# A change to a kernel

A Trainium2 kernel in raw Bass. Each change is traced through the code before it is run; then its result is given, and at the end why.

## The inputs

From the reference program:

~~~python
D_MODEL = 1024
BATCH = 1
SEQ = 512
DEPTH = 2
N_MIXERS = 2
N_ATTN_LAYERS = (DEPTH + 1) // 2
N_POOL_LAYERS = DEPTH // 2
N_HEADS = 8
HEAD_DIM = D_MODEL // (2 * N_HEADS)
V_DIM = 2 * HEAD_DIM
QK_WIDTH = 2 * N_HEADS * HEAD_DIM
ROT_DIM = HEAD_DIM // 4
ROPE_THETA = 500000.0
Q_BLOCK = 128
SUBLN_EPS = 1e-5
POOL_WINDOWS = (2, 4, 8, 16)
N_POOL_GROUPS = len(POOL_WINDOWS)
POOL_GROUP_DIM = D_MODEL // N_POOL_GROUPS
N_GROUPS = 4
EXPERTS_PER_GROUP = 8
N_EXPERTS = N_GROUPS * EXPERTS_PER_GROUP
TOP_K = 2
D_EXPERT = D_MODEL // 2
MOE_BLOCK = 128
ROUTER_BIAS_SCALE = 0.01
DEEPNORM_ALPHA = (2 * DEPTH) ** 0.25
DEEPNORM_BETA = (8 * DEPTH) ** -0.25
LN_EPS = 1e-5
DEPTH_2 = 1
CHUNK = 64
ATT_HEADS = 8
HEAD_DIM_2 = 64
ATT_WIDTH = ATT_HEADS * HEAD_DIM_2
LRU_WIDTH = D_MODEL - ATT_WIDTH
LRU_BLOCKS = 8
LRU_BLOCK_DIM = LRU_WIDTH // LRU_BLOCKS
CONV_WIDTH = 4
LRU_C = 8.0
TOP_K_INNER = 2
D_EXPERT_2 = 256
RMS_EPS = 1e-6
IN_COLS = sum(IN_SIZES)
def setup_inputs(seed=0):
    out = dict(first_inputs(seed))
    for name, value in second_inputs(seed + 1).items():
        if name != "x":
            out[name + "_2"] = value
    return out
def setup_inputs(seed=0):
    import zlib
    import numpy as np
    out = dict(_drawn_inputs(seed))
    spreads = {}
    factors = {'pool_scale': 3.202,
     'moe_b_grp_router': 6.057,
     'moe_b_exp_router': 3.154,
     'b_a_2': 8.0,
     'b_x_2': 8.0,
     'b_group_2': 8.0,
     'b_inner_2': 4.156}
    for name, (base, spread) in spreads.items():
        noise = np.random.default_rng([zlib.crc32(name.encode()), seed]).standard_normal(out[name].shape)
        drawn = base * np.exp(spread * noise) if base else spread * noise
        out[name] = __import__('jax').numpy.asarray(drawn.astype(out[name].dtype))
    for name, factor in factors.items():
        out[name] = (out[name] * factor).astype(out[name].dtype)
    return out
~~~

## The kernel

This version passes the check below. Parts that the changes do not touch are left out, as marked.

~~~python
import concourse.bass as bass
from concourse import mybir
from contextlib import ExitStack
D = 1024
S = 512
P = 128
T = S // P
K = D // P
E = 32
NG = 4
BLK = 64
MAIN = 64
# ... lines 13 to 24 left out
def weight_plan(w):
# ... lines 26 to 31 left out
    def rows(name, ap, width):
        for n in range(width // 512):
            for kk in range(2):
                add(name, ap[512 * kk:512 * kk + 512, 512 * n:512 * n + 512].rearrange("(k p) n -> p k n", p=P))
    rows("v", w["qkv"][:, 2 * D:3 * D], D)
    for pair in range(4):
        cols("qk", w["qkv"], 256 * pair)
        cols("qk", w["qkv"], D + 256 * pair)
    rows("wo", w["wo"], D)
# ... lines 41 to 45 left out
    rows("pout", w["pout"], D)
# ... lines 47 to 57 left out
    rows("out2", w["out2"], D)
    first["moe2"] = len(units)
    return units, first
def program(nc, t):
# ... lines 62 to 74 left out
    y_rows = nc.dram_tensor("y_rows", (rows_, D), f32, kind="Internal").ap()
    with ExitStack() as c:
# ... lines 77 to 83 left out
        h = sb("h", [P, T, D])
        hT = sb("hT", [P, K, S])
        ring = [sb(f"ring{i}", [P, UW]) for i in range(UNITS)]
        work = sb("work", [P, 18432])
# ... lines 88 to 92 left out
        bank = [c.enter_context(nc.psum_tensor(f"bank{i}", [P, 512], f32)) for i in range(8)]
        lnp = work[:, 16384:18432]
        def wk(lo, n, parts=(0, P)):
            return work[parts[0]:parts[1], lo:lo + n]
# ... lines 97 to 124 left out
        class Steps:
            def __init__(self, name, buffers, used, base, first_row):
                self.slot, self.sel = sem(f"{name}_slot"), sem(f"{name}_sel")
                self.xt, self.xT, self.sg = sem(f"{name}_xt"), sem(f"{name}_xT"), sem(f"{name}_sg")
                self.hg, self.ht, self.hT = sem(f"{name}_hg"), sem(f"{name}_ht"), sem(f"{name}_hT")
# ... lines 130 to 133 left out
            def at_mixture(self, l):
                self.n0, self.x0, self.sel0 = E * l, (E + 2) * l, (E // 2 + 2) * l
# ... lines 136 to 142 left out
        class Mixture:
            def __init__(self, l):
                self.l, self.F, self.base = l, FDIM[l], first[f"moe{l}"]
                self.upb = 6 if self.F == 512 else 3
                self.ov_units = sem(f"ov{l}_units")
                self.ov = Steps(f"ov{l}", 1, sem(f"ov{l}_used"), 1, E)
            def main(self):
# ... lines 150 to 153 left out
        steps = Steps("main", 2, units_used, 0, 0)
# ... lines 155 to 161 left out
                self.lam_in, self.lam_ex, self.var = sem("at_lam_in"), sem("at_lam_ex"), sem("at_var")
                self.std = sem("at_std")
                self.ckp, self.ck = sem("at_ckp"), sem("at_ck")
        class Pooling:
            def __init__(self):
                self.u, self.p, self.g = sem("po_u"), sem("po_p"), sem("po_g")
                self.y = sem("po_y")
        class Second:
            def __init__(self):
                self.copied, self.conv, self.pairs = sem("b2_copied"), sem("b2_conv"), sem("b2_pairs")
                self.sp_in, self.sp_e, self.decay = sem("b2_sp_in"), sem("b2_sp_e"), sem("b2_decay")
                self.tau, self.m2, self.mult = sem("b2_tau"), sem("b2_m2"), sem("b2_mult")
                self.free, self.f, self.f_in = sem("b2_free"), sem("b2_f"), sem("b2_f_in")
                self.f_e, self.c, self.lruT = sem("b2_f_e"), sem("b2_c"), sem("b2_lruT")
        par, at, po, b2 = Parameters(), Attention(), Pooling(), Second()
        ln3_done = sem("ln3_done")
        norm_var, norm_std = sem("norm_var"), sem("norm_std")
        def waits(eng, step_sem):
            count = [0]
            def link(ins):
                count[0] += 1
                ins.then_inc(step_sem, 1)
                eng.wait_ge(step_sem, count[0])
            return link
        def wait_unit(eng, u):
            eng.wait_ge(unit_loaded[u % UNITS], 16 * (u // UNITS + 1))
        t_units = [u for n in ("qk", "pin", "rec", "gate", "q2", "k2")
                   for u in range(first[n], first[n] + {"qk": 8, "pin": 4}.get(n, 2))]
        b_halves = [first[n] + 2 * i for n, k in (("v", 2), ("wo", 2), ("pout", 2), ("v2", 1), ("out2", 2))
                    for i in range(k)]
        def wait_half(eng, u, half):
            if half:
                eng.wait_ge(units_used, u + 1)
            else:
                eng.wait_ge(half_unit, t_units.index(u) + 1)
        def wait_tile(eng, u, tt):
            if tt == T - 1:
                eng.wait_ge(units_used, u + 2)
            else:
                eng.wait_ge(tile_done, 3 * b_halves.index(u) + tt + 1)
        def over_blocks(eng, body):
            for s in range(TURN):
                body(0, s)
            with eng.Fori(1, E // TURN) as i:
                for s in range(TURN):
                    body(i, s)
        sel = [wk(512 * i, 512).rearrange("p (t n) -> p t n", t=T) for i in range(2)]
        xgT = [wk(1024 + 1024 * i, 1024).rearrange("p (k n) -> p k n", k=K) for i in range(2)]
        pos = wk(7572, T * (E + 4)).rearrange("p (t n) -> p t n", t=T)
        rowA = wk(7716, T * E).rearrange("p (t n) -> p t n", t=T)
        oslot = wk(7844, T)
        sg, hg = wk(3072, 512, (BLK, P)), wk(3584, 512, (BLK, P))
        hgT = wk(4096, 256)
        ysb = [wk(4352 + 512 * i, 512) for i in range(2)]
        wr = wk(5376, 288).rearrange("p (k n) -> p k n", k=K)
        rbias = wk(5664, 36)
        logit = wk(5700, 144).rearrange("p (t n) -> p t n", t=T)
        gpad = wk(5844, 32).rearrange("p (t n) -> p t n", t=T)
        g8 = wk(5876, 32).rearrange("p (t n) -> p t n", t=T)
        e8 = wk(5908, 32).rearrange("p (t n) -> p t n", t=T)
        emask = wk(5940, 128).rearrange("p (t n) -> p t n", t=T)
        em = wk(6068, 128).rearrange("p (t n) -> p t n", t=T)
        hot1 = wk(6196, 128).rearrange("p (t n) -> p t n", t=T)
        hot2 = wk(6324, 128).rearrange("p (t n) -> p t n", t=T)
        hots = wk(6452, 128).rearrange("p (t n) -> p t n", t=T)
        rank = wk(6580, 128).rearrange("p (t n) -> p t n", t=T)
        rowE = wk(6708, 128).rearrange("p (t n) -> p t n", t=T)
        nblk, ovend, ovdiff, zero32 = (wk(6836 + 32 * i, 32) for i in range(4))
        ovcmp = wk(6964, 512).rearrange("p (j n) -> p j n", j=16)
        def over_tiles(v, n):
            return v.unsqueeze(1).to_broadcast([P, T, n])
        def over_last(v, n):
            return v.unsqueeze(2).to_broadcast([P, v.shape[1], n])
        ovf = wk(7476, 17)
        tokf = wk(7500, 64)
# ... lines 237 to 243 stand in the diff
            return v.rearrange("p (q k) -> p q k", k=k)
        GU, DN, XT, HT, RT, CT = bank[0], bank[1], [bank[2], bank[6]], bank[3], bank[4], bank[5]
        v1 = wk(0, 4096).rearrange("p (t d) -> p t d", t=T)
        o1 = wk(4096, 4096).rearrange("p (t d) -> p t d", t=T)
        qT = [wk(8192 + 512 * i, 512) for i in range(4)]
        kT = [wk(10240 + 512 * i, 512) for i in range(4)]
        prob = [wk(12288 + 512 * i, 512) for i in range(2)]
        abuf = [wk(13312 + 512 * i, 512) for i in range(2)]
        aT = wk(14336, 512)
        raw = [wk(14848 + 512 * i, 512) for i in range(2)]
        rtmp = wk(15872, 512)
        ropec, ropes = wk(16384, 512), wk(16896, 512)
        subg = sm(0, 128)
        lamv = sm(128, 256).rearrange("p (a n) -> p a n", a=4)
        stats = sm(384, 12).rearrange("p (a n) -> p a n", a=2)
        mv = sm(396, 8).rearrange("p (t n) -> p t n", t=T)
        rstd = sm(404, 4)
        mx, negmax = sm(408, 2), sm(410, 2)
        rs, rr = sm(412, 2), sm(414, 2)
        lam = sm(416, 4)
        sumsq = sm(420, 32).rearrange("p (t n) -> p t n", t=T)
        orstd = sm(452, 32).rearrange("p (t n) -> p t n", t=T)
        rstd2 = sm(484, 4)
        ojunk = sb("ojunk", [P, P])[:, :]
        PAD = 16
        uT = wk(0, K * (S + PAD)).rearrange("p (k n) -> p k n", k=K)
        win = [wk(4224 + 1056 * i, 1056).rearrange("p (k n) -> p k n", k=2) for i in range(2)]
        pT = wk(6336, 4096).rearrange("p (k n) -> p k n", k=K)
        yT = wk(10432, 4096).rearrange("p (k n) -> p k n", k=K)
        pscale = sm(0, 8)
        def quad(lo):
            return wk(lo, 2048).rearrange("p (k n) -> p k n", k=4)
        bx, br, bi, bg, be = (quad(2048 * i) for i in range(5))
        q2T, k2T, v2 = quad(10240), quad(12288), quad(14336)
        fb = [wk(lo, 512, (0, 8)) for lo in (16384, 16896, 17920, 14336)]
        lg2, p2T = [wk(512 * i, 512) for i in range(3)], [wk(1536 + 512 * i, 512) for i in range(2)]
        p2, ckb = [wk(2560 + 512 * i, 512) for i in range(2)], [wk(3584 + 512 * i, 512) for i in range(2)]
        att2 = wk(4608, 2048).rearrange("p (t d) -> p t d", t=T)
        score2 = [bank[0], bank[1], bank[6]]
        negmax2 = sm(128, 3)
        wab = wk(17408, 512).rearrange("p (a c n) -> p a c n", a=2, c=4)
        convp = sm(0, 32)
        wf = sm(32, 64).rearrange("p (k n) -> p k n", k=K)
        bfg = sm(96, 1, (0, 8))
        spl = sm(100, 20)
        rs2, rr2 = sm(160, 4), sm(164, 4)
        taps = convp[:, 0:16].rearrange("p (w c) -> p w c", w=4)
        SERIES = 8
        R_REC, R_GATE, R_F, R_Q, R_LRU, R_K, R_V, R_END = 0, 4, 8, 9, 13, 21, 25, 29
        block = c.enter_context(nc.Block())
        @block.sync
        def _(sp):
            def load(u):
                if u >= UNITS:
                    sp.wait_ge(units_used, u - UNITS + 1)
                sp.dma_start(ring[u % UNITS][:, :], units[u]).then_inc(unit_loaded[u % UNITS], 16)
            def expert_units(m, l, e):
                gate, up, down = experts[l]
                if m.F == 512:
                    for kk in range(2):
                        for a in (gate, up):
                            yield a[e].rearrange("(p k) n -> p k n", p=P)[:, 4 * kk:4 * kk + 4, :]
                    for kk in range(2):
                        yield down[e].rearrange("(p k) n -> p k n", p=P)[:, 2 * kk:2 * kk + 2, :]
                else:
                    for a in (gate, up):
                        yield a[e].rearrange("(p k) n -> p k n", p=P)
                    yield down[e].rearrange("(p k) n -> p k n", p=P)
            def mixture(l):
                m = moe[l]
                def body(i, s):
                    for q, src in enumerate(expert_units(m, l, TURN * i + s)):
                        u = m.base + m.upb * s + q
                        sp.wait_ge(units_used, u - UNITS + 1 + TURN * m.upb * i)
# ... lines 318 to 361 left out
        def _(pe):
            def project_tokens(u, banks, half, th):
                v = ring[u % UNITS][:, :].rearrange("p (k n) -> p k n", k=K)
                for k in range(K):
                    mm = pe.matmul(banks[:, 256 * th:256 * th + 256], v[:, k, 128 * half:128 * half + 128],
                                   hT[:, k, 256 * th:256 * th + 256], start=(k == 0), stop=(k == K - 1))
                if th == 1:
                    mm.then_inc(units_used if half else half_unit, 1)
            def project_turned(name, src, u0):
                s = turns[name]
                def chunks(i0, th):
                    for i in range(i0, i0 + 2):
                        if th == 0:
                            wait_unit(pe, u0 + i)
                        for half in range(2):
                            project_tokens(u0 + i, bank[2 * i + half], half, th)
# ... lines 378 to 385 left out
            def project_t(u, banks, half, ks=range(K)):
                v = ring[u % UNITS][:, :].rearrange("p (k n) -> p k n", k=K)
                for k in ks:
                    mm = pe.matmul(banks[:, :], v[:, k, 128 * half:128 * half + 128], hT[:, k, :],
                                   start=(k == 0), stop=(k == K - 1))
                    if k == K - 1:
                        mm.then_inc(units_used if half else half_unit, 1)
            def project_b(u, operand, banks):
                for kk in range(2):
                    wait_unit(pe, u + kk)
                    v = ring[(u + kk) % UNITS][:, :].rearrange("p (k n) -> p k n", k=4)
                    for tt in range(T):
                        for k in range(4):
                            mm = pe.matmul(banks[tt][:, :], operand[:, 4 * kk + k, P * tt:P * tt + P], v[:, k, :],
                                           start=(kk + k == 0), stop=(kk + k == 4))
                        if tt == T - 1:
                            mm.then_inc(units_used, 1)
                        elif kk == 1:
                            mm.then_inc(tile_done, 1)
            def turn(name, src, chunks=K, tiles=range(T)):
                s = turns[name]
                for tt in tiles:
# ... lines 408 to 411 left out
                    for kk in range(chunks // 4):
                        for k in range(4):
                            mm = pe.transpose(bank[(2 * tt + kk) % 8][:, P * k:P * k + P],
                                              src[:, tt, P * (4 * kk + k):P * (4 * kk + k) + P], ident)
                        mm.then_inc(tiles_turned, 1)
            pe.wait_ge(const_loaded, 16)
            turn("x", h)
            pe.wait_ge(tiles_copied, turns["x"].copied_all)
            for n in range(2):
                project_b(first["v"] + 2 * n, hT, bank[4 * n:4 * n + 4])
            def chunk_unit(cc):
                pair, n = cc // 4, cc % 4
                return first["qk"] + 2 * pair + n // 2, n % 2
            def head_place(hh):
                return qT[hh % 4], kT[hh % 4]
            def scores(g):
                hh, qb = g // 4, g % 4
                if qb == 0:
                    pe.wait_ge(at.rope, 4 * (hh // 2) + 3 + hh % 2)
                q_, k_ = head_place(hh)
                for m in range(2):
                    rows = slice(64 * m, 64 * m + 64)
                    pe.matmul(bank[2 + 2 * (g % 2) + m][:, 0:P * (qb + 1)], q_[rows, P * qb:P * qb + P],
                              k_[rows, 0:P * (qb + 1)], start=True, stop=True).then_inc(at.sc, 1)
            def values(g):
                hh, qb = g // 4, g % 4
                pe.wait_ge(at.a, g + 1)
                for b in range(qb + 1):
                    mm = pe.transpose(bank[6][:, P * b:P * b + P], abuf[g % 2][:, P * b:P * b + P], ident)
                mm.then_inc(at.at, 1)
                pe.wait_ge(at.aT, g + 1)
                for b in range(qb + 1):
                    mm = pe.matmul(bank[7][:, 0:P], aT[:, P * b:P * b + P], v1[:, b, P * hh:P * hh + P],
                                   start=(b == 0), stop=(b == qb))
                mm.then_inc(at.av, 1)
            def permute(cc):
                pe.wait_ge(at.raw, cc + 1)
                pe.matmul(bank[cc % 2][:, :], rope_p, raw[cc % 2], start=True, stop=True).then_inc(at.perm, 1)
            pe.wait_ge(at.v, 2 * T)
            for step in range(5 * 8):
                pair, st = step // 8, step % 8
                if pair < 4:
                    cc = 4 * pair + st // 2
                    u, half = chunk_unit(cc)
                    if st % 2 == 0:
                        if cc >= 2:
                            pe.wait_ge(at.rope, cc - 1)
                        wait_unit(pe, u)
                    project_t(u, bank[cc % 2], half, range(4 * (st % 2), 4 * (st % 2) + 4))
                if pair >= 1:
                    scores(step - 8)
                if st % 2 == 0 and 1 <= 4 * pair + st // 2 <= 16:
                    permute(4 * pair + st // 2 - 1)
                if step > 8:
                    values(step - 9)
            values(31)
            turn("o1", o1)
            pe.wait_ge(tiles_copied, turns["o1"].copied_all)
            for n in range(2):
                project_b(first["wo"] + 2 * n, hT, bank[4 * n:4 * n + 4])
            turn("mix0", hn)
            def mixture(l, before, src):
                m = moe[l]
                main = m.main()
                F, half_f = m.F, m.F // 128
                pe.wait_ge(tiles_copied, turns[before].copied_all)
                pe.wait_ge(routing.router_loaded, 64 * l + (64 if l < 2 else 112))
                for tt in range(T):
                    for k in range(K):
                        mm = pe.matmul(RT[:, 36 * tt:36 * tt + 36], hT[:, k, P * tt:P * tt + P], wr[:, k, :],
                                       start=(k == 0), stop=(k == K - 1))
                mm.then_inc(routing.logits, 1)
                pe.wait_ge(routing.onehots, l + 1)
                for tt in range(T):
                    for t0 in range(tt + 1):
                        mm = pe.matmul(CT[:, 32 * tt:32 * tt + 32], tri if t0 == tt else ones, hots[:, t0, :],
                                       start=(t0 == 0), stop=(t0 == tt))
                for t0 in range(T):
                    mm = pe.matmul(CT[:, 128:160], ones, hots[:, t0, :], start=(t0 == 0), stop=(t0 == T - 1))
                mm.then_inc(routing.ranks, 1)
                def turn_block(k, out, rows, eye):
# ... lines 493 to 505 stand in the diff
                        for kk in range(2):
                            need(2 * kk)
                            need(2 * kk + 1)
                            for k in range(4):
                                for a in range(2):
                                    v = unit(2 * kk + a).rearrange("p (k n) -> p k n", k=4)
                                    mm = pe.matmul(GU[BLK * a:BLK * a + BLK, :], xT_[:, 4 * kk + k, :], v[:, k, :],
                                                   start=(kk + k == 0), stop=(kk + k == 4))
                            mm.then_inc(b.used, 2)
                    else:
                        need(0)
                        need(1)
                        for k in range(K):
                            for a in range(2):
                                v = unit(a).rearrange("p (k n) -> p k n", k=K)
                                mm = pe.matmul(GU[BLK * a:BLK * a + BLK, 0:F], xT_[:, k, :], v[:, k, :],
# ... lines 522 to 532 stand in the diff
                        need(m.upb - F // 256 + kk)
                        v = unit(m.upb - F // 256 + kk).rearrange("p (k n) -> p k n", k=2)
                        for k in range(2):
                            for n in range(2):
                                mm = pe.matmul(DN[BLK * n:BLK * n + BLK, :], hT_[:, 2 * kk + k, :],
                                               v[:, k, 512 * n:512 * n + 512],
                                               start=(kk + k == 0), stop=(2 * kk + k == half_f - 1))
                        mm.then_inc(b.used, 1)
                pe.wait_ge(main.sel, main.sel0 + 1)
                turn_rows(main, 0, 0, P)
                turn_rows(main, 0, 1, P)
                def body(i, s):
                    pair, of_pair = s // 2, s % 2
                    def unit(q):
                        return ring[(m.base + m.upb * s + q) % UNITS][:, :]
# ... lines 548 to 557 stand in the diff
                pe.wait_ge(routing.indices, m.l + 1)
                count = pe.value_load(ovi[0:1, 16:17], min_val=0, max_val=OVF)
                with pe.If(count > 0):
                    with pe.Fori(0, count) as j:
                        pe.wait_ge(m.ov.sel, j + 1)
                        turn_rows(m.ov, 0, 0, BLK)
                        turn_rows(m.ov, 0, 1, BLK)
                        expert(m.ov, j, xgT[0][:, :, 0:BLK], 2 * j + 2, lambda q: ring[(m.base + q) % UNITS][:, :],
                               lambda q: pe.wait_ge(m.ov_units, 16 * m.upb * j + 16 * m.upb), None)
            mixture(0, "mix0", hn)
            project_turned("ffn0", h, first["pin"])
            u = first["pgrp"]
            wait_unit(pe, u)
            v = ring[u % UNITS][:, :].rearrange("p (k n) -> p k n", k=K)
            for g in range(4):
                pe.wait_ge(po.p, g + 1)
                for half in range(2):
                    for k in range(2):
                        mm = pe.matmul(bank[2 * g + half][:, :], v[:, 2 * g + k, P * half:P * half + P],
                                       pT[:, 2 * g + k, :], start=(k == 0), stop=(k == 1))
                    if g < 3 or half == 0:
                        mm.then_inc(po.g, 1)
            mm.then_inc(units_used, 1)
            pe.wait_ge(po.y, K)
            for n in range(2):
                project_b(first["pout"] + 2 * n, yT, bank[4 * n:4 * n + 4])
            turn("mix1", hn)
            mixture(1, "mix1", hn)
            project_turned("rms0", hn, first["rec"])
            def bank_of(r):
                if r >= 8:
                    pe.wait_ge(b2.copied, r - 7)
                return bank[r % 8]
            def results(name, r):
                for u in range(first[name], first[name] + 2):
                    wait_unit(pe, u)
                    for half in range(2):
                        project_t(u, bank_of(r), half)
                        r += 1
            pe.wait_ge(par.wf, 16)
            bk = bank_of(R_F)
            for k in range(K):
                mm = pe.matmul(bk[0:8, :], wf[:, k, :], hT[:, k, :], start=(k == 0), stop=(k == K - 1))
            mm.then_inc(b2.f, 1)
            results("q2", R_Q)
            pe.wait_ge(par.wab, 64)
            for ch in range(4):
                pe.wait_ge(b2.conv, ch + 1)
                for a in range(2):
                    bk = bank_of(R_LRU + 2 * ch + a)
                    for b in range(2):
                        half = slice(64 * b, 64 * b + 64)
                        mm = pe.matmul(bk[half, :], wab[half, a, ch, :], bx[half, ch, :], start=True, stop=True)
                    mm.then_inc(b2.pairs, 1)
            results("k2", R_K)
            pe.wait_ge(b2.copied, R_V - 8 + 4)
            project_b(first["v2"], hT, [bank[(R_V + tt) % 8] for tt in range(T)])
            pe.wait_ge(b2.copied, R_END)
            pe.wait_ge(b2.c, 1)
            def spread_c(hh):
                if hh >= 1:
                    pe.wait_ge(at.ck, hh)
                pe.matmul(bank[7][:, :], ident[0:8, hh:hh + 1].to_broadcast([8, P]), fb[0],
                          start=True, stop=True).then_inc(at.ckp, 1)
            def scores2(g):
                hh, qb = g // 4, g % 4
                half = slice(64 * (hh % 2), 64 * (hh % 2) + 64)
                if g >= 3:
                    pe.wait_ge(at.negmax, 64 + g - 2)
                pe.matmul(score2[g % 3][:, 0:P * (qb + 1)], q2T[half, hh // 2, P * qb:P * qb + P],
                          k2T[half, hh // 2, 0:P * (qb + 1)], start=True, stop=True).then_inc(at.sc, 1)
            def turn_p2(g):
                qb = g % 4
                pe.wait_ge(at.exp, 64 + g + 1)
                for b in range(qb + 1):
                    mm = pe.transpose(bank[2 + g % 2][:, P * b:P * b + P], p2[g % 2][:, P * b:P * b + P], ident)
                mm.then_inc(at.at, 1)
            def values2(g):
# ... lines 636 to 639 left out
                for b in range(qb + 1):
                    mm = pe.matmul(bank[4 + g % 2][:, 0:64], p2T[g % 2][:, P * b:P * b + P],
                                   v2[:, b, 64 * hh:64 * hh + 64], start=(b == 0), stop=(b == qb))
                mm.then_inc(at.av, 1)
# ... lines 644 to 658 left out
            for n in range(2):
                project_b(first["out2"] + 2 * n, hT, bank[4 * n:4 * n + 4])
# ... lines 661 to 663 left out
        def _(act):
            def turned(name, chunks=K, tiles=range(T)):
                s = turns[name]
                for tt in tiles:
                    for kk in range(chunks // 4):
                        n = chunks // 4 * tt + kk + 1
                        act.wait_ge(tiles_turned, s.copied0 + n)
                        act.activation(hT[:, 4 * kk:4 * kk + 4, P * tt:P * tt + P],
# ... lines 672 to 699 left out
            for step in range(5 * 8 + 1):
# ... lines 701 to 712 left out
                if step < 32 and step % 2:
                    cc = step // 2
                    pair, n = cc // 4, cc % 4
                    wait_half(act, first["qk"] + 2 * pair + n // 2, n % 2)
# ... lines 717 to 722 left out
            def mixture(l):
                m = moe[l]
                main = m.main()
                F = m.F
# ... lines 727 to 732 left out
                def expert(b, j, s, reuse):
                    act.wait_ge(b.used, b.base + m.upb * j + m.upb - F // 256)
                    act.activation(sg[:, 0:F], GU[0:BLK, 0:F], ACT.Silu).then_inc(b.sg, 1)
                    act.wait_ge(b.used, b.base + m.upb * j + m.upb)
                    if reuse is not None:
                        act.wait_ge(b.y_stored[s], b.store0[s] + reuse)
                    act.activation(ysb[s], DN[:, :], ACT.Copy).then_inc(b.ysb, 1)
                    act.wait_ge(b.ysb, b.n0 + j + 1)
# ... lines 741 to 744 left out
                def body(i, s):
                    first_turn = type(i) is int
                    reuse = None if first_turn and s < 2 and l == 0 else 32 * (s // 2) + 16 * TURN * i
                    expert(main, TURN * i + s, s % 2, reuse)
# ... lines 749 to 751 left out
                with act.If(count > 0):
                    for s in range(2):
                        act.wait_ge(main.y_stored[s], main.store0[s] + 32 * E // 2)
# ... lines 755 to 852 left out
        def _(dve):
# ... lines 854 to 859 left out
            def layer_norm(which, done, count0):
# ... lines 861 to 868 left out
                for tt in range(T):
                    link(dve.tensor_scalar(h[:, tt, :], h[:, tt, :], mv[:, tt, 0:1], rstd[:, tt:tt + 1],
                                           ALU.subtract, ALU.mult))
                    link(dve.tensor_tensor(h[:, tt, :], h[:, tt, :], lnp[:, 0:D], ALU.mult))
                    dve.tensor_tensor(dealt(hn[:, tt, :], K), as_dealt(h[:, tt, :], K), as_dealt(lnp[:, D:2 * D], K),
                                      ALU.add).then_inc(done, 1)
                dve.wait_ge(done, count0 + T)
            def rms_norm(gain, par_sem, dst, done, count0, eps):
# ... lines 877 to 880 left out
                link(dve.tensor_scalar(rstd, rstd, 1.0 / D, eps, ALU.mult, ALU.add))
# ... lines 882 to 903 left out
            def tile_normal(tt, which, done, count0):
# ... lines 905 to 907 left out
                link(dve.scalar_tensor_tensor(out=h[:, tt, :], in0=h[:, tt, :], scalar=mv[:, tt, 0:1], in1=lnp[:, 0:D],
                                              op0=ALU.subtract, op1=ALU.mult))
                dve.scalar_tensor_tensor(out=h[:, tt, :], in0=h[:, tt, :], scalar=rstd[:, tt:tt + 1],
                                         in1=lnp[:, D:2 * D], op0=ALU.mult, op1=ALU.add).then_inc(done, 1)
                dve.wait_ge(done, count0 + tt + 1)
            def tile_square(tt, dst):
# ... lines 914 to 918 left out
                dve.tensor_scalar(r, r, 1.0 / D, 1e-6, ALU.mult, ALU.add).then_inc(norm_var, 1)
# ... lines 920 to 946 left out
            def rope(cc):
                dve.wait_ge(at.perm, cc + 1)
                pair, n = cc // 4, cc % 4
                dst = (qT if n < 2 else kT)[(2 * pair + n % 2) % 4]
# ... lines 951 to 991 left out
            def mixture(l):
                m = moe[l]
                main = m.main()
                F = m.F
# ... lines 996 to 1012 left out
                link(dve.tensor_tensor(emask, over_tiles(con[:, C_GRP:C_GRP + E], E), over_last(tokf[:, 60:64], E),
                                       ALU.is_equal))
                link(dve.tensor_tensor(em, logit[:, :, NG:NG + E], emask, ALU.mult))
                link(dve.tensor_scalar(emask, emask, BIG, -BIG, ALU.mult, ALU.add))
                link(dve.tensor_tensor(em, em, emask, ALU.add))
                best(em, e8, T)
                dve.tensor_copy(tokf[:, 52:56], top8[:, T:2 * T, 0])
                link(dve.tensor_copy(tokf[:, 56:60], top8[:, T:2 * T, 1]))
                expert_row = over_tiles(con[:, C_IO:C_IO + E], E)
                dve.tensor_tensor(hot1, expert_row, over_last(tokf[:, 52:56], E), ALU.is_equal)
                link(dve.tensor_tensor(hot2, expert_row, over_last(tokf[:, 56:60], E), ALU.is_equal))
                dve.tensor_tensor(hots, hot1, hot2, ALU.add).then_inc(routing.onehots, 1)
                dve.tensor_tensor(tokf[:, 0:16].rearrange("p (t n) -> p t n", t=T), gpad[:, :, 0:NG],
                                  over_last(g8[:, :, 0], NG), ALU.subtract)
                link(dve.tensor_tensor(tokf[:, 16:20], e8[:, :, 1], e8[:, :, 0], ALU.subtract))
                dve.sem_inc(routing.exp_in, 1)
                dve.wait_ge(routing.onehots, l + 1)
                dve.wait_ge(routing.ranks, l + 1)
                dve.tensor_copy(ovdiff, CT[:, 128:160])
                link(dve.tensor_copy(rank, CT[:, 0:128].rearrange("p (t n) -> p t n", t=T)))
                link(dve.scalar_tensor_tensor(out=rowE, in0=rank, scalar=float(MAIN), in1=hots,
                                              op0=ALU.is_lt, op1=ALU.mult))
                link(dve.scalar_tensor_tensor(out=rowE, in0=rank, scalar=1.0, in1=rowE, op0=ALU.add, op1=ALU.mult))
                link(dve.tensor_scalar(pos[:, :, 0:E], rowE, -1.0, None, ALU.add))
                slots = over_tiles(con[:, C_SLOT:C_SLOT + BLK], BLK)
                def select(buf, e):
                    for n in range(2):
                        ins = dve.tensor_tensor(sel[buf][:, :, BLK * n:BLK * n + BLK], slots,
                                                pos[:, :, bass.ds(e + n, 1)].to_broadcast([P, T, BLK]), ALU.is_equal)
                    ins.then_inc(main.sel, 1)
                def copy_rows(b, buf, half, count, width):
                    dve.wait_ge(b.xt, b.x0 + count)
                    dve.tensor_copy(xgT[buf][:, 4 * half:4 * half + 4, 0:width],
                                    XT[half][:, :].rearrange("p (k n) -> p k n", k=4)[:, :, 0:width])\
                        .then_inc(b.xT, 1)
                select(0, 0)
                select(1, 2)
                copy_rows(main, 0, 0, 1, P)
                copy_rows(main, 0, 1, 2, P)
                nth = len(rank_thresholds())
                over = ovcmp[:, 0:nth, :]
                link(dve.tensor_tensor(over, ovdiff.unsqueeze(1).to_broadcast([P, nth, E]),
                                       over_last(con[:, C_TH:C_TH + nth], E), ALU.is_gt))
                link(dve.tensor_reduce(nblk, over.rearrange("p k n -> p n k"), AX, ALU.add))
                link(dve.tensor_tensor_scan(ovend, nblk, zero32, 0.0, ALU.add, ALU.add))
                link(dve.tensor_tensor(ovdiff, ovend, nblk, ALU.subtract))
                link(dve.tensor_scalar(ovdiff, ovdiff, float(BLK), float(E * BLK - MAIN), ALU.mult, ALU.add))
                link(dve.scalar_tensor_tensor(out=ovdiff, in0=con[:, C_IO:C_IO + E], scalar=-float(BLK), in1=ovdiff,
                                              op0=ALU.mult, op1=ALU.add))
                link(dve.scalar_tensor_tensor(out=rowE, in0=rank, scalar=float(MAIN), in1=over_tiles(ovdiff, E),
                                              op0=ALU.is_ge, op1=ALU.mult))
                link(dve.tensor_tensor(rowE, rowE, rank, ALU.add))
                link(dve.scalar_tensor_tensor(out=rowE, in0=expert_row, scalar=float(BLK), in1=rowE,
                                              op0=ALU.mult, op1=ALU.add))
                dve.tensor_tensor(hot1, hot1, rowE, ALU.mult)
                dve.tensor_tensor(hot2, hot2, rowE, ALU.mult)
                link(dve.scalar_tensor_tensor(out=rowA, in0=rowE, scalar=1.0, in1=hots, op0=ALU.add, op1=ALU.mult))
                dve.tensor_reduce(tokf[:, 44:48], hot1, AX, ALU.add)
                dve.tensor_reduce(tokf[:, 48:52], hot2, AX, ALU.add)
                link(dve.tensor_scalar(rowA, rowA, -1.0, None, ALU.add))
                dve.tensor_copy(idx[:, :], tokf[:, 44:52])
                link(dve.tensor_tensor(ovcmp[:, 0:OVF, :], ovend.unsqueeze(1).to_broadcast([P, OVF, E]),
                                       over_last(con[:, C_J:C_J + OVF], E), ALU.is_le))
                link(dve.tensor_reduce(ovf[:, 0:OVF], ovcmp[:, 0:OVF, :], AX, ALU.add))
                link(dve.tensor_scalar(ovf[:, 0:OVF], ovf[:, 0:OVF], float(E - 1), None, ALU.min))
                dve.tensor_copy(ovi[:, 0:OVF], ovf[:, 0:OVF])
                dve.tensor_copy(ovi[:, 16:17], ovend[:, E - 1:E]).then_inc(routing.indices, 1)
                dve.wait_ge(routing.exp_out, l + 1)
                dve.tensor_reduce(tokf[:, 40:44], tokf[:, 20:36].rearrange("p (t n) -> p t n", t=T), AX, ALU.add)
                link(dve.tensor_scalar(tokf[:, 16:20], tokf[:, 36:40], 1.0, None, ALU.add))
                link(dve.tensor_tensor(tokf[:, 40:44], tokf[:, 40:44], tokf[:, 16:20], ALU.mult))
                link(dve.reciprocal(wts[:, 0, :], tokf[:, 40:44]))
                link(dve.tensor_tensor(wts[:, 1, :], wts[:, 0, :], tokf[:, 36:40], ALU.mult))
                def expert(b, j, ahead):
# ... lines 1087 to 1096 stand in the diff
                    if s % 2:
                        select(pair % 2, j + 3)
                over_blocks(dve, body)
                dve.wait_ge(routing.indices, m.l + 1)
                count = dve.value_load(ovi[0:1, 16:17], min_val=0, max_val=OVF)
                with dve.If(count > 0):
                    with dve.Fori(0, count) as j:
                        e = dve.value_load(ovi[0:1, bass.ds(j, 1)], min_val=0, max_val=E - 1)
                        dve.tensor_scalar(oslot, rowA[:, :, bass.ds(e, 1)], con[:, bass.ds(C_OB + j, 1)], None,
                                          ALU.subtract).then_inc(m.ov.slot, 1)
                        dve.wait_ge(m.ov.slot, j + 1)
                        dve.tensor_tensor(sel[0][:, :, 0:BLK], slots, over_last(oslot, BLK), ALU.is_equal)\
                            .then_inc(m.ov.sel, 1)
                        copy_rows(m.ov, 0, 0, 2 * j + 1, BLK)
                        copy_rows(m.ov, 0, 1, 2 * j + 2, BLK)
                        expert(m.ov, j, None)
            mixture(0)
            for tt in range(T + 1):
                if tt < T:
                    combine_tile(0, tt)
                    tile_variance(tt)
                if tt >= 1:
                    tile_normal(tt - 1, par.ln1, tiles_written, turns["ffn0"].src0)
            link(dve.memset(uT[:, :, 0:PAD], 0.0))
            for i in range(2):
                link(dve.memset(win[i][:, :, 0:PAD], 0.0))
            for g in range(4):
                dve.wait_ge(po.u, 2 * g + 2)
                src = uT[:, 2 * g:2 * g + 2, :]
                width = 1
                for d in range(g + 1):
                    dst = win[d % 2]
                    link(dve.tensor_tensor(dst[:, :, PAD:], src[:, :, PAD:], src[:, :, PAD - width:PAD + S - width],
                                           ALU.add))
                    src, width = dst, 2 * width
                pg = pT[:, 2 * g:2 * g + 2, :]
                u_ = uT[:, 2 * g:2 * g + 2, PAD:]
                link(dve.scalar_tensor_tensor(out=pg, in0=src[:, :, PAD:], scalar=1.0 / width, in1=u_,
                                              op0=ALU.mult, op1=ALU.subtract))
                for k in range(2):
                    link(dve.tensor_tensor(pg[:, k, 0:PAD], src[:, k, PAD:2 * PAD],
                                           con[:, C_INV + PAD * g:C_INV + PAD * g + PAD], ALU.mult))
                    link(dve.tensor_tensor(pg[:, k, 0:PAD], pg[:, k, 0:PAD], u_[:, k, 0:PAD], ALU.subtract))
                dve.sem_inc(po.p, 1)
            residual(first["pout"], ALPHA)
            layer_norm(par.ln2, tiles_written, turns["mix1"].src0)
            mixture(1)
            for tt in range(T + 2):
                if tt < T:
                    combine_tile(1, tt)
                    tile_variance(tt)
                if 1 <= tt <= T:
                    tile_normal(tt - 1, par.ln3, ln3_done, 0)
                    tile_square(tt - 1, hn)
                if tt >= 2:
                    tile_rms(tt - 2, rms0_gain, par.rms0, hn, tiles_written)
            dve.wait_ge(tiles_written, turns["rms0"].src_all)
            def log1p(y, w, acc):
                link(dve.tensor_scalar(w, y, 2.0, None, ALU.add))
                link(dve.reciprocal(w, w))
                link(dve.tensor_tensor(y, y, w, ALU.mult))
                link(dve.tensor_tensor(w, y, y, ALU.mult))
                link(dve.tensor_scalar(acc, w, 1.0 / (2 * SERIES + 1), None, ALU.mult))
                for n in range(SERIES - 1, -1, -1):
                    link(dve.scalar_tensor_tensor(out=acc, in0=acc, scalar=1.0 / (2 * n + 1), in1=w if n else y,
                                                  op0=ALU.add, op1=ALU.mult))
            dve.wait_ge(par.conv, 128)
            lm, sy, sw, sacc, sp8 = convp[:, 28:32], spl[:, 0:4], spl[:, 4:8], spl[:, 8:12], spl[:, 12:16]
            link(dve.scalar_tensor_tensor(out=sy, in0=lm, scalar=-1.0, in1=lm, op0=ALU.mult, op1=ALU.min))
            dve.sem_inc(b2.sp_in, 1)
            dve.wait_ge(b2.sp_e, 1)
            log1p(sy, sw, sacc)
            link(dve.tensor_scalar(sp8, lm, -1.0, 0.0, ALU.mult, ALU.max))
            link(dve.scalar_tensor_tensor(out=sp8, in0=sacc, scalar=2.0, in1=sp8, op0=ALU.mult, op1=ALU.add))
# ... lines 1171 to 1207 left out
            for ch in range(4):
                dve.tensor_tensor(hT[:, 4 + ch, :], bx[:, ch, :], bg[:, ch, :], ALU.mult).then_inc(b2.lruT, 1)
# ... lines 1210 to 1239 left out
            rms_norm(lnp[:, 0:D], par.rms1, hn, tiles_written, turns["rms1"].src0, 1e-6)
            mixture(2)
            for tt in range(T + 1):
# ... lines 1243 to 1245 left out
                if tt >= 1:
                    tile_rms(tt - 1, lnp[:, D:2 * D], par.rms2, hn, out_ready)
        @block.gpsimd
        def _(pool):
# ... lines 1250 to 1254 left out
            def load_norm(s, layer, half, after, count):
                pool.wait_ge(after, count)
                bcast(lnp[:, 0:D], t["ln_g"][layer, half:half + 1, :], s, D)
                bcast(lnp[:, D:2 * D], t["ln_b"][layer, half:half + 1, :], s, D)
            load_norm(par.ln0, 0, 0, at.rope, 16)
            def mixture(l, before):
                m = moe[l]
                main = m.main()
# ... lines 1263 to 1278 left out
                for s in range(2):
                    pool.wait_ge(main.y_stored[s], main.store0[s] + 32 * E // 2)
# ... lines 1281 to 1296 left out
            bcast(rms0_gain, t["mix_norm_2"], par.rms0, D)
# ... lines 1298 to 1316 left out
            bcast(lnp[:, 0:D], t["ffn_norm_2"], par.rms1, D)
            bcast(lnp[:, D:2 * D], t["final_norm_2"].unsqueeze(0), par.rms2, D)
# ... lines 1319 to 1354 left out
def kernel(**inputs):
# ... lines 1356 to 1366 left out
    aps["out"] = nc.dram_tensor("out_0_dram", (1, S, D), _mybir.dt.float32, kind="ExternalOutput").ap()
# ... lines 1368 to 1370 left out
~~~

## The check

Each version is built for the chip and then run in the instruction-level simulator with its race detector on. The run must end, and the outputs must be finite and agree with the reference within bounds. A version can fail by a data race, a semaphore race, a deadlock, NaN or inf, wrong values, a read of memory that it has not written, or a refusal by the build. The simulator fills memory that was never written with NaN and refuses most reads of bytes that still belong to an earlier tile.

## Change 1, to the kernel above

~~~diff
--- before.py
+++ after.py
@@ -237,7 +237,7 @@
         wts = wk(7564, 8).rearrange("p (k t) -> p k t", k=2)
         ygat = [[wk(8192 + 2048 * i + 1024 * k, 1024) for k in range(2)] for i in range(T)]
         hn = wk(8192, 8192).rearrange("p (t d) -> p t d", t=T)[:, :, 0:D]
-        rms0_gain = wk(1024, D)
+        rms0_gain = wk(3072, D)
         def dealt(v, k):
             return v.rearrange("p (k q) -> p q k", k=k)
         def as_dealt(v, k):
@@ -493,13 +493,14 @@
                     if k == 0:
                         return pe.matmul(out, rows, eye, start=True, stop=True)
                     return pe.transpose(out, rows, eye)
-                def turn_rows(b, buf, half, width):
-                    for k in range(4):
+                def turn_rows(b, buf, half, width, ks=range(4)):
+                    for k in ks:
                         for tt in range(T):
                             c0 = P * (4 * half + k)
                             mm = pe.matmul(XT[half][:, P * k:P * k + width], src[:, tt, c0:c0 + P],
                                            sel[buf][:, tt, 0:width], start=(tt == 0), stop=(tt == T - 1))
-                    mm.then_inc(b.xt, 1)
+                    if ks[-1] == 3:
+                        mm.then_inc(b.xt, 1)
                 def expert(b, j, xT_, turned_, unit, need, ahead):
                     pe.wait_ge(b.xT, b.x0 + turned_)
                     if F == 512:
@@ -522,11 +523,13 @@
                                                start=(k == 0), stop=(k == K - 1))
                         mm.then_inc(b.used, 2)
                     if ahead is not None:
-                        ahead()
+                        ahead(range(3))
                     pe.wait_ge(b.hg, b.n0 + j + 1)
                     for k in range(half_f):
                         mm = turn_block(k, HT[:, BLK * k:BLK * k + BLK], hg[:, P * k:P * k + P], ident[BLK:P, BLK:P])
                     mm.then_inc(b.ht, 1)
+                    if ahead is not None:
+                        ahead(range(3, 4))
                     pe.wait_ge(b.hT, b.n0 + j + 1)
                     hT_ = hgT.rearrange("p (k n) -> p k n", k=4)
                     for kk in range(F // 256):
@@ -548,10 +551,10 @@
                     def need(q):
                         u = m.base + m.upb * s + q
                         pe.wait_ge(unit_loaded[u % UNITS], 16 * (u // UNITS + 1) + 16 * (TURN * m.upb // UNITS) * i)
-                    def ahead():
-                        if of_pair == 0:
+                    def ahead(ks):
+                        if of_pair == 0 and ks[0] == 0:
                             pe.wait_ge(main.sel, main.sel0 + TURN // 2 * i + pair + 2)
-                        turn_rows(main, (pair + 1) % 2, of_pair, P)
+                        turn_rows(main, (pair + 1) % 2, of_pair, P, ks)
                     expert(main, TURN * i + s, xgT[pair % 2][:, :, BLK * of_pair:BLK * of_pair + BLK],
                            TURN * i + 2 * pair + 2, unit, need, ahead)
                 over_blocks(pe, body)
@@ -1087,10 +1090,10 @@
                     dve.wait_ge(b.sg, b.n0 + j + 1)
                     dve.tensor_tensor(dealt(hg[:, 0:F], F // P), as_dealt(sg[:, 0:F], F // P),
                                       as_dealt(GU[BLK:P, 0:F], F // P), ALU.mult).then_inc(b.hg, 1)
+                    dve.wait_ge(b.ht, b.n0 + j + 1)
+                    dve.tensor_copy(hgT[:, 0:F // 2], HT[:, 0:F // 2]).then_inc(b.hT, 1)
                     if ahead is not None:
                         ahead()
-                    dve.wait_ge(b.ht, b.n0 + j + 1)
-                    dve.tensor_copy(hgT[:, 0:F // 2], HT[:, 0:F // 2]).then_inc(b.hT, 1)
                 def body(i, s):
                     pair, j = s // 2, TURN * i + s
                     expert(main, j, lambda: copy_rows(main, (pair + 1) % 2, s % 2, j + 3, P))
~~~

### Trace

1. Hunks in order.
   - `rms0_gain` moves from `wk(1024, D)` to `wk(3072, D)`, i.e. `work` columns 3072..4095.
   - `turn_rows` takes `ks` and increments `b.xt` only if `ks[-1] == 3`.
   - PE `expert` calls `ahead(range(3))` before the `hg` wait and `ahead(range(3, 4))` after the `b.ht` increment.
   - PE `ahead(ks)` waits on `main.sel` only for `of_pair == 0 and ks[0] == 0`.
   - DVE `expert` copies `HT` to `hgT` (`b.hT`) first, and only then runs `ahead()`, the copy `XT` -> `xgT` (`b.xT`).

2. Counts on `xt`. `range(3)[-1]` is 2, so no increment. `range(3, 4)[-1]` is 3, one increment. The default `range(4)[-1]` is 3, so the two start-up calls and the overflow calls still give one each. Main total: 2 + 32 = 34, matching `self.x0 = (E + 2) * l`. DVE waits for `x0 + j + 3`: body 0 waits for 3 (two start-up calls plus body 0), body 15 for 18, body 31 for 34. The increment sits on the k = 3, tt = 3 matmul. TensorE matmuls complete in program order, as the Trainium skill's TensorE page states, so k = 0..2 have landed by then.

3. Can the split wait forever? PE body j: GU matmuls, ahead k = 0..2, wait `hg`, transposes, `ht`, ahead k = 3 with `xt`, wait `hT`, down matmuls. DVE body j: wait `sg`, `hg`, wait `ht`, copy `hgT` with `hT`, wait `xt`, copy `xgT`. DVE needs `ht` before `xt`, and PE issues them in that order. PE needs `hT`, which DVE gives without needing `xt`. ACT needs only `used`. With the old DVE order `xt` would have been awaited before `ht`, still producible. No cycle inside a body.

4. Across bodies: PE starts body j with `b.xT >= x0 + 2*pair + 2`. Body 0 needs 2, from start-up. Body 2 needs 4, the copies of bodies 0 and 1. Body 31 needs 32, the copies through body 29. Every copy needed depends on an `xt` from an earlier PE body. The `sel` wait in body 2p is `sel0 + p + 2`, counting the Fori term; DVE gives two at the start and one after each odd body. Body 2 needs 3, given after body 1's copy, whose `xt` PE already issued. Body 30 needs 17, given after body 29. The k = 3 call needs no further `sel` wait, because the k = 0..2 call earlier on PE took it.

5. Is `sel` overwritten before k = 3 reads it? `select(pair % 2, j + 3)` after body 2p+1 rewrites `sel[p % 2]`. Its last readers are the ahead matmuls of bodies 2p-2 and 2p-1, whose `xt` DVE awaited in the `copy_rows` of those bodies. Bodies 2p and 2p+1 read the other buffer. That closes for p = 1 (readers bodies 0 and 1) and p = 15 (readers 28 and 29).

6. XT banks. Body 2p writes `XT[0]` (bank 2), body 2p+1 `XT[1]` (bank 6). DVE's copy for an even body j is now later and may run beside PE's body j+1. Does PE write the bank being read? Body j+1 uses the other bank. Body j+2 reuses it: for body 2 the start wait is 4, including body 0's copy, the third. For body 3 the wait is also 4, including body 1's copy, the fourth. So neither overwrite nor bank collision occurs. While DVE reads `HT` (bank 3), PE writes k = 3 into bank 2 or 6: different banks. The start flag of k = 3 clears `has_written` bits only, not the finished data of k = 0..2.

7. GU, bank 0. Even bodies start behind the previous body's copy; is GU free for odd bodies? PE has already awaited `hg` of body j, which DVE raises on reading `GU[BLK:P]`, itself behind `sg`, ACT's read of `GU[0:BLK]`. Both readers are finished. DN (bank 1): body j+1's down matmuls lie behind `hT`, `ht`, `hg` and `sg` of j+1, and ACT issues that Silu after awaiting `b.ysb` for j.

8. `hgT` and `hg`. DVE rewrites `hgT` for j+1 after `ht` of j+1, whose transposes follow body j's down matmuls on PE. `hg` for j+1 is written after DVE awaited `ht` for j. `xgT[(pair+1) % 2]` is written after `xt` of body j, which follows every GU matmul of pair-1. In body 2p+1 PE reads `xgT[p % 2]`, while the late copy of body 2p writes the other buffer.

9. Tail of a mixture, PE side: body 31's k = 3 matmuls read `hn`, which overlaps `ygat` from 8192. They come before body 31's down matmuls on PE, hence before `used`, ACT's `ysb`, and the stores. Pool has `pool.wait_ge(main.y_stored[s], main.store0[s] + 32 * E // 2)` for both s: 512 = 32 * 16, 16 blocks of 32 each. The reads are over before gathers behind that wait.

10. Tail, DVE side: the copy of body 31 writes `xgT[0]` (1024..2047; pair 15, so buffer 0) and is no longer ordered before the y stores. Which later accesses could meet it? A gain DMA at 1024 would have; the gain is now at 3072. `uT` in 0..4223 is padded by DVE itself and filled after projections that depend on `tiles_written`, raised by later DVE instructions. The bank 6 read is likewise ahead of those on the FIFO VectorE queue, and the following linked steps wait for completion. Overflow's `sel[0]` and `xgT[0]` writes come from DVE after the main body, and PE waits for `m.ov.sel` before reusing XT.

11. New gain bytes: 3072..4095 hold `sg` (3072..3583) and `hg` (3584..4095) on partitions 64..127. `hgT` starts at 4096 and `xgT[1]` ends at 3071, so neither overlaps. Last users in body 31: ACT writes `sg`, DVE reads it and writes `hg`, PE transposes `hg`, raises `ht`; then `hT`, `used`, `ysb`, stores. All precede the `y_stored` wait. The printed `bcast(rms0_gain, ...)` stands after the pool's mixture definition, on the same queue; the lines just before it and the overflow branch are left out. An overflow block's `sg` and `hg` likewise precede its own y store, which the gather of those rows needs.

12. Until the gain is read by `tile_rms(..., rms0_gain, par.rms0, ...)`, who could write 3072..4095? `tile_square` goes to `hn` at 8192 and up, and `ygat` is there too. `br` covers 2048..4095, but block-2 results need the full projection: `project_tokens` increments only for `th == 1`, over tokens 256..511, which needs all hn tiles, hence every `tile_rms`. The old place lay inside `bx`, filled in the same phase.

13. Weighing: counts, banks, buffers and wait order hold for first, middle and last bodies. The riskiest new access is the gain DMA over `sg`/`hg`; the `main.y_stored` wait closes it for the main blocks, with the overflow wait unseen. The late `xgT[0]` copy has no foreign partner once the gain has moved. A pass is forecast.

Verdict before the run: it passes the check (chance of passing: 90 in 100).

### Result

The version passed the check. It also gave the right result on a Trainium2 chip.

## Why change 1 passed

A near version failed with a data race:

~~~text
RaceCondition: Single-core race (core 0)
WRITE(work) without proper synchronization with prior op WRITE(work) which is DVE instruction #941, but this WRITE is only synchronized with DVE instructions through #940. The current op is SDMA packets on SWDGE queue 0 (qPoolDynamic) engines 0,1,2,3,4,5,6,7,8,9,10,11,12,13,14,15 (#38 on engine 0).
Prior Instruction I-7517 : DVE TensorCopy wait:S[main_xt]>=R[DVE_tmp_7514] out=[dt.float32@work_set+1536:[[18432, 128], [1, 512]]] in=[dt.float32@bank6_set:[[512, 128], [1, 512]]]  update:S[main_xT]++1
[cut]
~~~

From that version to this one:

~~~diff
--- before.py
+++ after.py
@@ -238,5 +238,5 @@
         ygat = [[wk(8192 + 2048 * i + 1024 * k, 1024) for k in range(2)] for i in range(T)]
         hn = wk(8192, 8192).rearrange("p (t d) -> p t d", t=T)[:, :, 0:D]
-        rms0_gain = wk(1024, D)
+        rms0_gain = wk(3072, D)
         def dealt(v, k):
             return v.rearrange("p (k q) -> p q k", k=k)
~~~

The riskiest edit is the DVE reordering. Each `expert` now copies `HT` into `hgT` and raises `b.hT` before `ahead()` copies `XT` into `xgT`. The end-of-mixture chain is `hT`, down matmuls, `used`, ACT's `ysb` copy, the y store, then pool's `main.y_stored` wait. It therefore no longer covers the last `xgT` copy. Before the change that copy preceded the `hgT` copy on DVE, so the chain covered it, even with the gain at 1024.

The near version kept `rms0_gain = wk(1024, D)`, columns 1024..2047. Its message names the DVE TensorCopy from bank6 to work+1536, width 512. That is half 1 of `xgT[0]`, the copy made by block 31. The SWDGE write is synchronised only through DVE #940 (likely the `hgT` copy), and the TensorCopy is #941. The message does not name the DMA's source; it is likely the gain broadcast.

`rms0_gain = wk(3072, D)` moves the load onto `sg` and `hg`. Their last main-block uses precede `ht`, hence `hT` and the stores, so the same pool wait covers them. The rule, that a write must be ordered after the earlier write of the same bytes, comes from the message. The chain comes from the code.

The trace in hindsight. Steps 10 and 11 decided it: the late copy lies outside the store chain, and `sg`/`hg` lie inside it. The near version's message confirms step 10's remark that a gain DMA at 1024 would have met the copy.

Step 10, "the copy of body 31 writes `xgT[0]` (1024..2047": it writes half 1 only, 1536..2047, as the message shows.

Step 3, "ACT needs only `used`": in `expert` ACT also waits on `b.y_stored[s]` (when `reuse` is set) and on `b.ysb`. Step 3's conclusion stands, because those stores belong to earlier blocks.

Steps 9, 11 and 12 rested in part on left-out pool and ACT lines. The pass settles, for this input, the open doubt about the wait before the gain load. It does not show whether an overflow block ran.

To carry over. When a copy is moved behind the instruction whose semaphore starts a completion chain, list every later writer of that copy's destination which relied on the chain, including DMAs of parameters into reused scratch.
